# A change to a kernel

A Trainium2 kernel in Tile. Each change is traced through the code before it is run; then its result is given, and at the end why.

## The inputs

From the reference program:

~~~python
D_MODEL = 1024
BATCH = 1
SEQ = 1024
DEPTH = 2
GRID_W = 64
CHUNK = 128
Q_BLOCK = 128
D_A = D_MODEL // 2
H_A = 8
HD_A = D_A // H_A
D_B = D_MODEL // 2
HEAD_DIM = 64
H_B = D_B // HEAD_DIM
KV_HEADS = 2
Q_PER_KV = H_B // KV_HEADS
D_KV = KV_HEADS * HEAD_DIM
ROPE_AXIS_DIM = HEAD_DIM // 2
ROPE_THETA = 10000.0
EPS = 1e-6
SPLITS = (D_A, D_A, D_A, D_B, D_KV, D_KV, D_B)
D_IN = sum(SPLITS)
D_MIX = D_A + D_B
DEPTH_2 = 1
N_MIXERS = 4
NORM_EPS = 1e-6
GLA_HEADS = 4
GLA_DK = D_MODEL // 2
GLA_DV = D_MODEL
GLA_RANK = 16
GLA_TAU = 16.0
GLA_CHUNK = 64
GLA_IN = 2 * GLA_DK + 2 * GLA_DV + GLA_RANK
RWKV_HEAD = 64
RWKV_HEADS = D_MODEL // RWKV_HEAD
RWKV_DECAY_RANK = 64
RWKV_A_RANK = 64
RWKV_GATE_RANK = 128
RWKV_GN_EPS = 64e-5
RWKV_SHIFT_MIXES = 6
SB_HEADS = 16
SB_HEAD_DIM = D_MODEL // SB_HEADS
SB_BLOCK = 128
ML_HEADS = 4
ML_DK = D_MODEL // 2
ML_DV = D_MODEL
ML_CHUNK = 64
ML_IN = 2 * ML_DK + 2 * ML_DV + 2 * ML_HEADS
FFN_DIM = 2816
CONV_WIDTH = 3
def setup_inputs(seed=0):
    out = dict(first_inputs(seed))
    for name, value in second_inputs(seed + 1).items():
        if name != "x":
            out[name + "_2"] = value
    return out
def setup_inputs(seed=0):
    import zlib
    import numpy as np
    out = dict(_drawn_inputs(seed))
    spreads = {}
    factors = {'ln_a_b': 2.915,
     'q_norm_g': 8.0,
     'k_norm_g': 8.0,
     'l0_norm1_2': 3.939,
     'l0_gla_b_alpha_2': 3.648,
     'l0_gla_out_norm_2': 8.0,
     'l0_norm2_2': 6.1,
     'l0_ffn_conv_b_2': 6.28,
     'final_norm_2': 2.891}
    for name, (base, spread) in spreads.items():
        noise = np.random.default_rng([zlib.crc32(name.encode()), seed]).standard_normal(out[name].shape)
        drawn = base * np.exp(spread * noise) if base else spread * noise
        out[name] = jnp.asarray(drawn.astype(out[name].dtype))
    for name, factor in factors.items():
        out[name] = (out[name] * factor).astype(out[name].dtype)
    return out
~~~

## The kernel

This version passes the check below. Parts that the changes do not touch are left out, as marked.

~~~python
from contextlib import ExitStack
import numpy as np
import concourse.bass as bass
import concourse.tile as tile
from concourse import mybir
F32 = mybir.dt.float32
F32R = mybir.dt.float32r
U32 = mybir.dt.uint32
AF = mybir.ActivationFunctionType
ALU = mybir.AluOpType
AX = mybir.AxisListType
PSUM = bass.MemoryType.PSUM
DRAM = bass.MemoryType.DRAM
EPS = 1e-6
NT = 8
KT = 8
FT = 22
N_WARM = 20
def build(tc, a):
    nc = tc.nc
    seq = [0]
    def T(pool, shape, tag, dt=F32, bufs=None):
        seq[0] += 1
        return pool.tile(shape, dt, tag=tag, name=f"{tag}_{seq[0]}", bufs=bufs)
    def opened(stack, name, side="left"):
        return stack.enter_context(tc.tile_pool(name=name, bufs=1, side=side, reuse_waits="tile"))
    def opened_psum(stack, name):
        return stack.enter_context(tc.tile_pool(name=name, bufs=1, space=PSUM, reuse_waits="tile"))
    def tt(out, in0, in1, op, eng=None):
        (eng or nc.vector).tensor_tensor(out=out, in0=in0, in1=in1, op=op)
    def stt(out, in0, scalar, in1, op0, op1):
        nc.vector.scalar_tensor_tensor(out=out, in0=in0, scalar=scalar, in1=in1, op0=op0, op1=op1)
    def mm(out, lhsT, rhs, start, stop):
        nc.tensor.matmul(out, lhsT, rhs, start=start, stop=stop)
    def act(out, in_, func, **kw):
        nc.scalar.activation(out=out, in_=in_, func=func, **kw)
    def load(out, in_):
        nc.sync.dma_start(out=out, in_=in_)
    def split(hi, lo, src, on_act=False):
        if on_act:
            nc.scalar.copy(hi, src)
        else:
            nc.vector.tensor_copy(hi, src)
        tt(lo, src, hi, ALU.subtract)
    top = ExitStack()
    top.enter_context(tc.manual_schedule(engines={mybir.EngineType.PE}))
    cst = opened(top, "cst")
    dram = top.enter_context(tc.tile_pool(name="dram", bufs=1, space=DRAM))
    ident = T(cst, [128, 128], "ident")
    load(ident, a["cst"][:, 0:128])
    identr = T(cst, [128, 128], "identr", F32R)
    nc.vector.tensor_copy(identr, ident)
    nhalf = T(cst, [128, 8], "nhalf")
    nc.vector.memset(nhalf, -0.5)
    def rstd_of(ss, n=1):
        v = T(cst, [128, n], f"ve{n}", bufs=4)
        nc.vector.tensor_scalar(out=v, in0=ss, scalar1=EPS, scalar2=None, op0=ALU.add)
        r = T(cst, [128, n], f"rs{n}", bufs=4)
        tt(r, v, nhalf[:, 0:n], ALU.pow, nc.gpsimd)
        return r
    def bcast(p, src, n, tag, bufs=1):
        t = T(p, [128, n], tag, bufs=bufs)
        load(t, src.broadcast_to([128, n]))
        return t
    xpool = opened(top, "xpool")
    def big(dt=F32R):
        return T(xpool, [128, 8192], "X", dt, bufs=2)
    def hT_half():
        return big().rearrange("p (s k t) -> p s k t", s=2, k=KT)
    class Weights:
        def __init__(self, names, p, p5, n5):
            self.p, self.p5, self.n5 = p, p5, n5
            self.chunks = [a[m][i] for m in names for i in range(a[m].shape[0])]
            self.done = []
            self.at = 0
        def get(self, n=1, ahead=4, on_act=False):
            i, self.at = self.at, self.at + n
            self.fill(ahead, on_act)
            return self.done[i:i + n]
        def fill(self, ahead, on_act=False):
            while len(self.done) < min(self.at + ahead, len(self.chunks)):
                i = len(self.done)
                raw = T(self.p, [128, 1024], "raw", bufs=2)
                load(raw, self.chunks[i])
                if i < self.n5 and (i - self.n5) % 8 > 2:
                    w = T(self.p5, [128, 2, 1024], "w5", F32R, bufs=5)
                else:
                    w = T(self.p, [128, 2, 1024], "w", F32R, bufs=3)
                split(w[:, 0], w[:, 1], raw, on_act)
                self.done.append(w)
    def to_T(src, dst, c0, ps_pool, n, k0=0):
        for j in range(0, n, 4):
            ps = T(ps_pool, [128, 4, 128], "tr", bufs=2)
            for k in range(4):
                nc.tensor.transpose(ps[:, k], src[:, (j + k) * 128:(j + k + 1) * 128], ident)
            split(dst[:, 0, k0 + j:k0 + j + 4, c0:c0 + 128],
                  dst[:, 1, k0 + j:k0 + j + 4, c0:c0 + 128], ps, on_act=True)
    def norm_scale(xt, xn, g):
        ss = T(cst, [128, 1], "ss", bufs=4)
        act(xn, xt, AF.Square, scale=1.0 / 32, accum_out=ss)
        r = rstd_of(ss)
        stt(xn, xt, r, g, ALU.mult, ALU.mult)
    def steps3(ps, L, R, ks, first, last):
        for k in ks:
            mm(ps, L(k, 0), R(k, 0), k == first, False)
            mm(ps, L(k, 0), R(k, 1), False, False)
            mm(ps, L(k, 1), R(k, 0), False, k == last)
    def mm3(ps, L, R, n):
        steps3(ps, L, R, range(n), 0, n - 1)
    def stat(hT, t):
        h, c = hT[t // 4], (t % 4) * 128
        return lambda k, s: h[:, s, k, c:c + 128]
    def wcols(ws, ncol):
        per = 1024 // ncol
        v = [w.rearrange("p s (k c) -> p s k c", c=ncol) for w in ws]
        return lambda k, s: v[k // per][:, s, k % per, :]
    def tok(src, t):
        return src[t * 128:(t + 1) * 128, :]
    class Norms:
        def __init__(self, src, g, tile, ps_pool, ahead=2):
            self.src, self.g, self.tile, self.ps, self.ahead = src, g, tile, ps_pool, ahead
            self.raw, self.ready, self.at, self.hT = [], [], 0, None
        def fetch(self):
            xt = self.tile("xt")
            load(xt, tok(self.src, len(self.raw)))
            self.raw.append(xt)
        def start(self):
            t = len(self.ready)
            if t < NT:
                if t == len(self.raw):
                    self.fetch()
                xn = self.tile("xn")
                norm_scale(self.raw[t], xn, self.g)
                self.ready.append(xn)
        def next(self):
            if self.at == NT:
                return
            if self.hT is None:
                self.hT = [hT_half(), hT_half()]
            while len(self.ready) < min(NT, self.at + self.ahead):
                self.start()
            t, self.at = self.at, self.at + 1
            to_T(self.ready[t], self.hT[t // 4], (t % 4) * 128, self.ps, KT)
            self.start()
    x_cur = a["x"]
    sW = ExitStack()
    pW = opened(top, "pW")
    W = Weights(["w_in0", "w_out0", "w_in1", "w_out1", "gla_w_in", "gla_w_out", "w_up", "w_down"],
                pW, opened(sW, "pW5"), 94)
    g_pre = T(cst, [128, 1024], "gpre")
    for l in range(2):
        sP = ExitStack()
        psL = opened_psum(sP, f"psA{l}")
        def tr(dt=F32):
            return T(psL, [128, 4, 128], "tr", dt, bufs=2)
        x_new = T(dram, [1024, 1024], f"x{l}")
        q_d = T(dram, [1024, 512], f"q{l}")
        y_d = T(dram, [1024, 512], f"y{l}")
        gb_d = T(dram, [512, 1024], f"gb{l}")
        sE = ExitStack()
        pE = opened(sE, f"pE{l}", "right")
        vn = [T(pE, [128, NT, 512], f"vn{s}", F32R) for s in range(2)]
        sN = ExitStack()
        pN = opened(sN, f"pN{l}", "right")
        norms = Norms(x_cur, g_pre, lambda tag: T(pN, [128, 1024], tag, bufs=2), psL)
        if l == 0:
            norms.fetch()
            load(g_pre, a["pre_g"][0:1, :].broadcast_to([128, 1024]))
            warm = tr()
            for _ in range(N_WARM):
                mm(warm[:, 0], ident, ident, True, True)
            norms.start()
            ws = W.get(4, 0, True)
            norms.start()
        else:
            ws = W.get(4)
        norms.next()
        hT = norms.hT
        lng = bcast(pE, a["ln_a_g"][l:l + 1, :], 512, "lng")
        lnb = bcast(pE, a["ln_a_b"][l:l + 1, :], 512, "lnb")
        sb = T(pE, [128, 8], "sb")
        load(sb, a["sb"][l])
        def token_block(ws, ncol, use, after=None, mid=None):
            for t in range(NT):
                ps = T(psL, [128, 512], "mm", bufs=6)[:, 0:ncol]
                for ks in (range(0, 4), range(4, KT)):
                    steps3(ps, stat(hT, t), wcols(ws, ncol), ks, 0, KT - 1)
                    if mid is not None and ks[0] == 0:
                        mid(t)
                use(t, ps)
                if after is not None:
                    after(t)
        def use_v(t, ps):
            st = T(pE, [128, 6], "bn", bufs=2)
            nc.vector.bn_stats(out=st, in_=ps)
            mv = T(pE, [128, 2], "mv", bufs=2)
            nc.vector.bn_aggr(out=mv, in_=st)
            r = rstd_of(mv[:, 1:2])
            v1 = T(pE, [128, 512], "t1", bufs=4)
            stt(v1, ps, mv[:, 0:1], lng, ALU.subtract, ALU.mult)
            stt(v1, v1, r, lnb, ALU.mult, ALU.add)
            split(vn[0][:, t], vn[1][:, t], v1, on_act=True)
        token_block(ws, 512, use_v, lambda t: norms.next(), lambda t: t == 0 and norms.next())
        sN.close()
        sY = ExitStack()
        pY = opened(sY, f"pY{l}", "right")
        yA = T(pY, [128, NT, 512], "yA")
        wsT = W.get()[0]
        def spatial(h):
            ps = T(psL, [128, 512], "mm", bufs=6)
            mm3(ps, lambda k, s: wsT[:, s, h * 128:h * 128 + 128],
                lambda k, s: vn[s][:, :, h * 64:h * 64 + 64], 1)
            act(yA[:, :, h * 64:h * 64 + 64], ps.rearrange("p (c d) -> p c d", d=64),
                AF.Identity, bias=sb[:, h:h + 1])
        late = []
        def use_g(t, ps):
            th = T(pE, [128, 512], "t1", bufs=4)
            act(th, ps, AF.Tanh, scale=0.5)
            stt(th, th, 1.0, ps, ALU.add, ALU.mult)
            late.append((t, th))
            if t >= 1:
                while late:
                    i, x = late.pop(0)
                    stt(yA[:, i], x, 0.5, yA[:, i], ALU.mult, ALU.mult)
        def after_g(t):
            if t == 0:
                for h in range(8):
                    spatial(h)
        token_block(W.get(4), 512, use_g, after_g)
        def use_u(t, ps):
            tt(yA[:, t], ps, yA[:, t], ALU.mult)
            load(tok(y_d, t), yA[:, t])
        token_block(W.get(4), 512, use_u)
        sY.close()
        sE.close()
        sR = ExitStack()
        pR = opened(sR, f"pR{l}", "right")
        Kst = T(pR, [128, 2, 2, 1024], "K", F32R)
        V = T(pR, [128, NT, 2, 192], "V", F32R)
        sT_ = ExitStack()
        pT = opened(sT_, f"pT{l}", "right")
        cs = T(pT, [128, 2, NT, 64], "cs")
        load(cs, a["rope"])
        tab = T(pT, [128, 2, 2, NT, 64], "tab")
        for i, (nm, sc) in enumerate((("q_norm_g", 0.125), ("k_norm_g", 1.0))):
            g = bcast(pT, a[nm][l:l + 1, :], 64, "g64")
            gsw = T(pT, [128, 64], "gsw")
            gv, sv = (x.rearrange("p (b u i) -> p b u i", u=2, i=16) for x in (g, gsw))
            for u in range(2):
                nc.vector.tensor_copy(sv[:, :, u], gv[:, :, 1 - u])
            for j, x in enumerate((g, gsw)):
                stt(tab[:, i, j], cs[:, j], sc, x.unsqueeze(1).broadcast_to([128, NT, 64]), ALU.mult, ALU.mult)
        def rope(dst, ps, n, i, t):
            sq = T(pT, [128, n * 64], f"sq{n}", bufs=2)
            act(sq, ps, AF.Square, scale=0.125)
            hv = lambda x: x.rearrange("p (h d) -> p h d", d=64)
            s = T(pT, [128, n], f"s{n}", bufs=2)
            nc.vector.tensor_reduce(out=s, in_=hv(sq), axis=AX.X, op=ALU.add)
            r = rstd_of(s, n)
            qn = T(pT, [128, n * 64], f"qn{n}", bufs=2)
            tt(hv(qn), hv(ps), r.unsqueeze(2).broadcast_to([128, n, 64]), ALU.mult)
            tt(hv(dst), hv(qn), tab[:, i, 0, t].unsqueeze(1).broadcast_to([128, n, 64]), ALU.mult)
            w4 = lambda x: x.rearrange("p (h b u i) -> p h b u i", b=2, u=2, i=16)
            st4 = tab[:, i, 1, t].rearrange("p (b u i) -> p b u i", u=2, i=16)
            for u in range(2):
                tt(w4(sq)[:, :, :, u, :], w4(qn)[:, :, :, 1 - u, :],
                   st4[:, :, u, :].unsqueeze(1).broadcast_to([128, n, 2, 16]), ALU.mult, nc.gpsimd)
            tt(dst, dst, sq, ALU.add)
        def use_q(t, ps):
            qr = T(pT, [128, 512], "t1", bufs=2)
            rope(qr, ps, 8, 0, t)
            load(tok(q_d, t), qr)
        token_block(W.get(4), 512, use_q)
        kds = {}
        def use_kv(t, ps):
            vv = ps[:, 128:256].rearrange("p (v d) -> p v d", d=64)
            nc.scalar.copy(V[:, t, :, 0:64], vv)
            tt(V[:, t, :, 64:128], vv, V[:, t, :, 0:64], ALU.subtract)
            nc.scalar.copy(V[:, t, :, 128:192], V[:, t, :, 0:64])
            kr = T(pT, [128, 128], "kr", bufs=2)
            rope(kr, ps[:, 0:128], 2, 1, t)
            kd = kds[t] = T(pT, [128, 2, 2, 2, 64], "kd", F32R, bufs=3)
            kb = kr.rearrange("p (v d) -> p v d", d=64).unsqueeze(2).broadcast_to([128, 2, 2, 64])
            nc.vector.tensor_copy(kd[:, 0], kb)
            tt(kd[:, 1], kb, kd[:, 0], ALU.subtract)
        def turn_k(t):
            kd = kds.pop(t)
            pk = tr(F32R)
            for s in range(2):
                for v in range(2):
                    nc.tensor.transpose(pk[:, s * 2 + v], kd[:, s, v].rearrange("p e d -> p (e d)"), identr)
            nc.scalar.copy(Kst[:, :, :, t * 128:t * 128 + 128], pk.rearrange("p (s v) t -> p s v t", s=2))
        token_block(W.get(2), 256, use_kv, lambda t: turn_k(t - 2) if t >= 2 else None)
        ws = W.get(4)
        for hf in range(2):
            for j in range(4):
                ps = T(psL, [128, 512], "mm", bufs=6)
                mm3(ps, wcols(ws[j:j + 1], 128), lambda k, s: hT[hf][:, s, k, :], KT)
                th = T(pT, [128, 512], "t1", bufs=2)
                act(th, ps, AF.Tanh, scale=0.5)
                stt(th, th, 1.0, ps, ALU.add, ALU.mult)
                load(gb_d[j * 128:(j + 1) * 128, hf * 512:hf * 512 + 512], th)
                if kds:
                    turn_k(min(kds))
        sT_.close()
        sP.close()
        sB = ExitStack()
        psL = opened_psum(sB, f"psB{l}")
        pB = opened(sB, f"pB{l}", "right")
        pQ = opened(sB, f"pQ{l}", "right")
        g_post = bcast(cst, a["post_g"][l:l + 1, :], 1024, "gpost")
        g_pre = bcast(cst, a["pre_g"][1:2, :] if l == 0 else a["norm1"], 1024, "gpre")
        XB = big(F32).rearrange("p (u k) -> p u k", u=8)
        XA = big().rearrange("p (u s k h t) -> p u s k h t", u=8, s=2, k=2, h=2)
        qf, ya = XB[:, 7, 0:512], XB[:, 7, 512:1024]
        count = [0, 0]
        qss, qTs, Ps, gbs, pos, yTs = {}, {}, {}, {}, {}, {}
        def prep_load(qt):
            load(qf, tok(q_d, qt))
            gbs[qt] = T(pB, [128, 4, 128], "gb", bufs=2)
            load(gbs[qt], gb_d[:, qt * 128:qt * 128 + 128].rearrange("(j p) t -> p j t", p=128))
            qs = qss[qt] = T(pQ, [128, 8, 2, 64], "qs", F32R)
            split(qs[:, :, 0], qs[:, :, 1], qf.rearrange("p (h d) -> p h d", d=64))
        def prep_turn(g):
            qt, kv = divmod(g, 2)
            qT = qTs[g] = T(pQ, [128, 4, 128], "qT", F32R, bufs=2)
            pq = tr(F32R)
            for k in range(4):
                nc.tensor.transpose(pq[:, k], qss[qt][:, 4 * kv + k].rearrange("p s d -> p (s d)"), identr)
            nc.scalar.copy(qT, pq)
        def scores(g):
            qt, kv = divmod(g, 2)
            sm = T(pQ, [128, 4], "sm", bufs=3)
            P = {}
            for hh in (0, 2, 1, 3):
                ps = T(psL, [128, 1024], "S", bufs=2)
                for c in range(2):
                    for s in range(2):
                        mm(ps[:, 512 * c:512 * c + 512], qTs[g][:, hh],
                           Kst[:, s, kv, 512 * c:512 * c + 512], s == 0, s == 1)
                    if c == 0:
                        yield
                nm = T(pQ, [128, 1], "nm", bufs=4)
                nc.vector.reduce_max(out=nm, in_=ps, axis=AX.X, negate=True)
                P[hh] = XB[:, count[1] % 7]
                count[1] += 1
                act(P[hh], ps, AF.Exp, bias=nm, accum_out=sm[:, hh:hh + 1])
                if hh == 3:
                    ri = T(pQ, [128, 4], "ri", bufs=3)
                    nc.vector.reciprocal(ri, sm)
                    rb = T(pQ, [128, 4, 64], "rb")
                    nc.vector.tensor_copy(rb, ri.unsqueeze(2).broadcast_to([128, 4, 64]))
                    Ps[g] = P, rb
                yield
        def turn(g, u):
            qt, kv = divmod(g, 2)
            P, rb = Ps[g]
            pr, k2 = divmod(u, 4)
            ptr = tr().rearrange("p (k e) t -> p k e t", k=2)
            for k in range(2):
                for e in range(2):
                    kt = 2 * k2 + k
                    nc.tensor.transpose(ptr[:, k, e], P[pr + 2 * e][:, kt * 128:kt * 128 + 128], ident)
            PT = XA[:, count[0] % 8]
            count[0] += 1
            split(PT[:, 0], PT[:, 1], ptr, on_act=True)
            return PT
        def gate(g):
            qt, kv = divmod(g, 2)
            rb = Ps[g][1]
            pr_ = tr()[:, 0:2]
            for j in range(2):
                nc.tensor.transpose(pr_[:, j], rb[:, 2 * j:2 * j + 2].rearrange("p h d -> p (h d)"), ident)
            gr = gbs[qt][:, 2 * kv:2 * kv + 2]
            stt(gr, gr, 0.5, pr_, ALU.mult, ALU.mult)
        def attend(g, u, PT):
            qt, kv = divmod(g, 2)
            pr, k2 = divmod(u, 4)
            if k2 == 0:
                pos[pr] = T(psL, [128, 512], "po", bufs=1)[:, 0:256]
            po = pos[pr]
            for k in range(2):
                kt = 2 * k2 + k
                for s in range(2):
                    mm(po, V[:, kt, kv, pr * 64:pr * 64 + 128], PT[:, s, k].rearrange("p h t -> p (h t)"),
                       kt == 0 and s == 0, kt == 7 and s == 1)
            if k2 == 3:
                mine, other = slice(64 * pr, 64 * pr + 64), slice(64 - 64 * pr, 128 - 64 * pr)
                ol = T(pB, [128, 256], "ol")
                nc.scalar.copy(ol[mine], po[other])
                tt(ol[mine], po[mine], ol[mine], ALU.add)
                gr = gbs[qt][mine, 2 * kv:2 * kv + 2]
                tt(gr, ol[mine].rearrange("p (j t) -> p j t", j=2), gr, ALU.mult)
                if kv == 1 and pr == 1:
                    yb = yTs[qt, 1] = T(pB, [128, 2, 4, 128], "yb", F32R)
                    split(yb[:, 0], yb[:, 1], gbs.pop(qt), on_act=True)
        def turn_ya(qt):
            load(ya, tok(y_d, qt))
            yTs[qt, 0] = T(pB, [128, 2, 4, 128], "ya", F32R)
            to_T(ya, yTs[qt, 0], 0, psL, 4)
        def project(qt):
            xt = T(pB, [128, 1024], "xt")
            load(xt, tok(x_cur, qt))
            tmp = T(pB, [128, 1024], "tmp")
            ss = T(cst, [128, 2], "ss2", bufs=2)
            for c in range(2):
                ps = T(psL, [128, 512], "o", bufs=1)
                for k in range(KT):
                    steps3(ps, lambda k, s: yTs[qt, k // 4][:, s, k % 4, :], wcols(wo[4 * c:4 * c + 4], 512),
                           [k], 0, KT - 1)
                    if k < KT - 1:
                        yield
                sl = slice(512 * c, 512 * c + 512)
                act(tmp[:, sl], ps, AF.Square, scale=1.0 / 32, accum_out=ss[:, c:c + 1])
                tt(tmp[:, sl], ps, g_post[:, sl], ALU.mult)
                if c == 1:
                    s = T(cst, [128, 1], "ss", bufs=4)
                    tt(s, ss[:, 0:1], ss[:, 1:2], ALU.add)
                    r = rstd_of(s)
                    stt(xt, tmp, r, xt, ALU.mult, ALU.add)
                    load(tok(x_new, qt), xt)
                yield
        wo = W.get(8)
        prep_load(0)
        prep_turn(0)
        prep_turn(1)
        for _ in scores(0):
            pass
        lag, proj, queue = [], None, []
        for g in range(2 * NT):
            qt, kv = divmod(g, 2)
            nxt = scores(g + 1) if g + 1 < 2 * NT else iter(())
            if kv == 0 and qt + 1 < NT:
                prep_load(qt + 1)
            for u in range(8):
                PT = turn(g, u)
                next(nxt, None)
                if u == 1:
                    gate(g)
                if u == 5 and g + 2 < 2 * NT:
                    prep_turn(g + 2)
                if kv == 0 and u == 2 and qt > 0:
                    queue.append(project(qt - 1))
                if queue and next(queue[0], 0) == 0:
                    queue.pop(0)
                    if queue:
                        next(queue[0])
                if kv == 1 and u == 7:
                    turn_ya(qt)
                lag.append((g, u, PT))
                if len(lag) > 2:
                    attend(*lag.pop(0))
        queue.append(project(NT - 1))
        while lag:
            attend(*lag.pop(0))
        for p in queue:
            for _ in p:
                pass
        sB.close()
        sR.close()
        x_cur = x_new
    x_new = T(dram, [1024, 1024], "xg")
    y_d = T(dram, [1024, 1024], "yg")
    sH = ExitStack()
    pY = opened(sH, "pY", "right")
    yTs = {0: [T(pY, [128, 2, 4, 128], f"yT{j}", F32R) for j in range(2)]}
    sG = ExitStack()
    pG = opened(sG, "pG", "right")
    pG4 = opened(sG, "pG4", "right")
    psG = opened_psum(sG, "psG")
    aT = T(pG, [33, 1024], "aT")
    nc.vector.memset(aT[32:33], 1.0)
    wup = T(pG, [33, 512], "wup")
    load(wup, a["w_alpha_up"])
    tri = T(pG, [128, 128], "tri")
    load(tri, a["cst"][:, 128:256])
    mask = T(pG, [128, 128], "mask")
    load(mask, a["cst"][:, 256:384])
    was = T(pG, [128, 1536], "kk", F32R)[:, 0:1024].rearrange("p (k c) -> p k c", k=8)
    def f4(dt=F32):
        return T(pG4, [128, NT, 128], "f4", dt, bufs=5)
    norms = Norms(x_cur, g_pre, lambda tag: f4().rearrange("p t i -> p (t i)"), psG)
    norms.start()
    norms.start()
    on = bcast(cst, a["gla_out_norm"], 1024, "gpost")
    def gmm(n=512):
        return T(psG, [128, 512], "mm", bufs=2)[:, 0:n]
    def split_alpha():
        wal = f4()
        load(wal, a["w_alpha_down"])
        nc.vector.tensor_copy(was, wal)
        tt(was[:, :, 16:32], wal[:, :, 16:32], was[:, :, 0:16], ALU.subtract)
    def alpha_low():
        for hf in range(2):
            ps = gmm()
            for k in range(KT):
                for s in range(2):
                    mm(ps, was[:, k], hT[hf][:, s, k, :], k == 0 and s == 0, k == KT - 1 and s == 1)
            nc.scalar.copy(aT[0:32, hf * 512:hf * 512 + 512], ps[0:32])
    def log_decay(h):
        z = T(psG, [128, NT, 128], "big")
        for t in range(NT):
            mm(z[:, t], aT[:, t * 128:t * 128 + 128], wup[:, h * 128:h * 128 + 128], True, True)
        la = f4()
        act(la, z, AF.Abs)
        act(la, la, AF.Exp, scale=-1.0)
        act(la, la, AF.Ln, bias=1.0)
        stt(la, z, 0.0, la, ALU.min, ALU.subtract)
        return la
    ch = lambda x: x.rearrange("p t (c i) -> p t c i", c=2)
    def decays(la):
        bT = T(psG, [128, NT, 128], "big")
        for i in range(NT):
            mm(bT[:, i], la[:, i], tri, True, True)
        eb, enb, ek = f4(), f4(), f4()
        act(enb, bT, AF.Exp, scale=-1.0)
        bl = T(pG, [128, NT, 2, 1], "bl")
        nc.vector.tensor_copy(bl, ch(bT)[:, :, :, 63:64])
        tt(ch(ek), bl.broadcast_to([128, NT, 2, 64]), ch(bT), ALU.subtract)
        act(ek, ek, AF.Exp)
        act(eb, bT, AF.Exp)
        eA = T(pG, [128, NT, 1], "eA")
        eB = T(pG, [128, NT, 1], "eB")
        eAB = T(pG, [128, NT, 1], "eAB")
        nc.vector.tensor_copy(eA, eb[:, :, 63:64])
        nc.vector.tensor_copy(eB, eb[:, :, 127:128])
        tt(eAB, eA, eB, ALU.mult)
        return eb, enb, ek, eA, eB, eAB
    def chunks(h, v, rs, kT, sT, q128, eAB):
        S = None
        for t in range(NT):
# ... lines 532 to 538 left out
            if t < NT - 1:
# ... lines 540 to 544 left out
                S = Sn
            ss = T(cst, [128, 1], "ss", bufs=4)
            y = T(pG, [128, 256], "y", bufs=2)
            act(y, po, AF.Square, scale=1.0 / 16, accum_out=ss)
            r = rstd_of(ss)
            stt(y, po, r, on[:, h * 256:h * 256 + 256], ALU.mult, ALU.mult)
            stt(y, y, 0.5, rs[t], ALU.mult, ALU.mult)
            load(y_d[t * 128:t * 128 + 128, h * 256:h * 256 + 256], y)
            yield
    ws = W.get(2, 6)
    split_alpha()
    norms.next()
    norms.next()
    hT = norms.hT
    for h in range(4):
        if h:
            ws = W.get(2, 6)
            la = log_decay(h)
        v = []
        for t in range(NT):
            if h == 0 and t == 6:
                alpha_low()
                la = log_decay(0)
            ps = gmm(256)
            mm3(ps, stat(hT, t), wcols(ws, 256), KT)
            v.append(T(pG, [128, 256], "v", bufs=8))
            nc.scalar.copy(v[t], ps)
            if h == 0:
                norms.next()
            elif t == 3:
                dec = decays(la)
        if h == 0:
            dec = decays(la)
        eb, enb, ek, eA, eB, eAB = dec
        kk = T(pG, [128, 1536], "kk").rearrange("p (t c i) -> p t c i", t=NT, c=3)
        ke = f4()
        ws = W.get(1, 6)
        for hf in range(2):
            ps = gmm().rearrange("p (t i) -> p t i", t=4)
            mm3(ps.rearrange("p t i -> p (t i)"), wcols(ws, 128), lambda k, s: hT[hf][:, s, k, :], KT)
# ... lines 585 to 592 left out
        ws = W.get(1, 6)
        for hf in range(2):
# ... lines 595 to 608 left out
        ws = W.get(2, 6)
        for t in range(NT):
# ... lines 611 to 625 left out
            elif t > 1:
                next(run)
            if h == 3 and t == 4:
                y0 = f4().rearrange("p t i -> p (t i)")
                load(y0, tok(y_d, 0))
            elif h == 3 and t > 5:
                to_T(y0[:, 512 * (t - 6):], yTs[0][t - 6], 0, psG, 4)
    sG.close()
    pH = opened(sH, "pH", "right")
    psH = opened_psum(sH, "psH")
    g_pre = bcast(cst, a["norm2"], 1024, "gpre")
    hT = [hT_half(), hT_half()]
    wo = W.get(8, 0)
    def turn_y(t):
        y = yrs.pop(t)
        yTs[t] = [T(pH, [128, 2, 4, 128], f"yT{j}", F32R, bufs=2) for j in range(2)]
        for j in range(2):
            to_T(y[:, 512 * j:], yTs[t][j], 0, psH, 4)
            yield
    def turn_x(t):
        xn = T(pH, [128, 1024], "xn", bufs=3)
        norm_scale(xts.pop(t), xn, g_pre)
        for j in (0, 4):
            to_T(xn[:, 128 * j:], hT[t // 4], (t % 4) * 128, psH, 4, j)
            yield
# ... lines 651 to 658 left out
        xt = xts[t] = T(pH, [128, 1024], "xt", bufs=3)
# ... lines 660 to 672 left out
    xn = T(cst, [128, 1024], "gpost")
# ... lines 674 to 676 left out
    x_cur = x_new
# ... lines 678 to 687 left out
    cv = {}
    def up_mm(ps, w, hf):
        mm3(ps[:, 512 * hf:512 * hf + 512], w, lambda k, s: hT[hf][:, s, k, :], KT)
    def up_use(n, ps):
        i, g = divmod(n, 2)
        j = i + FT * g
        c = cv[g] = T(pU, [128, 1024], f"c{g}")
        act(c, ps, AF.Identity, scale=cw[:, j, 2:3], bias=cb[:, j:j + 1])
        stt(c[:, 1:], ps[:, :1023], cw[:, j, 1:2], c[:, 1:], ALU.mult, ALU.add)
        stt(c[:, 2:], ps[:, :1022], cw[:, j, 0:1], c[:, 2:], ALU.mult, ALU.add)
        if g == 1:
            th = T(pU, [128, 1024], "th")
            act(th, cv[0], AF.Tanh, scale=0.5)
            stt(th, th, 1.0, cv[0], ALU.add, ALU.mult)
            stt(gs[:, i], th, 0.5, cv[1], ALU.mult, ALU.mult)
    def gsplit(n):
        gT = gX[:, n % 4]
        split(gT[:, 0], gT[:, 1], gs[:, n % FT])
        return gT
    first = [(wcols(W.get(1, 2), 128), T(psU, [128, 1024], "u", bufs=3)) for _ in range(3)]
    for hf in range(2):
        for n, (w, ps) in enumerate(first):
            up_mm(ps, w, hf)
            if hf == 0 and n == 1:
                to_T(xn, hT[1], 384, psU, KT)
            if hf == 1:
                up_use(n, ps)
    for n in range(3, 2 * FT):
        w = wcols(W.get(1, 2), 128)
        ps = T(psU, [128, 1024], "u", bufs=3)
        up_mm(ps, w, 0)
        if n == 2 * FT - 1:
            gX = big().rearrange("p (u s k) -> p u s k", u=4, s=2)
            gTs = [gsplit(k) for k in range(2)]
        up_mm(ps, w, 1)
        up_use(n, ps)
    sU.close()
    sD = ExitStack()
    pD = opened(sD, "pD", "right")
    psD = opened_psum(sD, "psD")
    acc = big(F32).rearrange("p (t c) -> p t c", t=NT)
    load(acc, x_cur.rearrange("(t p) c -> p t c", p=128))
    gf = bcast(cst, a["final_norm"], 1024, "gpre")
    n = 0
    last = 4
    ssd = T(pD, [128, 2, NT], "ssd")
    def finish(t):
        ss = T(cst, [128, 1], "ss", bufs=4)
        tt(ss, ssd[:, 0, t:t + 1], ssd[:, 1, t:t + 1], ALU.add)
        r = rstd_of(ss)
        stt(acc[:, t], acc[:, t], r, gf, ALU.mult, ALU.mult)
        load(tok(a["out"], t), acc[:, t])
    for c in range(2):
        ps = [T(psD, [128, 512], "d", bufs=8) for t in range(NT)]
        gT, ww = {}, {}
        def down(t, ks):
            steps3(ps[t], lambda k, s: gT[k][:, s, t * 128:t * 128 + 128], lambda k, s: ww[k][:, s], ks, 0, FT - 1)
# ... lines 745 to 769 left out
def _rope_tables():
    inv = np.float32(10000.0) ** (-np.arange(0, 32, 2, dtype=np.float32) / np.float32(32))
    s = np.arange(1024)
    row, col = (s // 64).astype(np.float32), (s % 64).astype(np.float32)
    ar, ac = row[:, None] * inv[None, :], col[:, None] * inv[None, :]
    cos = np.concatenate([np.cos(ar), np.cos(ar), np.cos(ac), np.cos(ac)], 1)
    sin = np.concatenate([-np.sin(ar), np.sin(ar), -np.sin(ac), np.sin(ac)], 1)
    t = np.stack([cos, sin]).astype(np.float32).reshape(2, 8, 128, 64)
    return np.ascontiguousarray(t.transpose(2, 0, 1, 3))
def _constants():
    i = np.arange(128)
    same = (i[:, None] // 64) == (i[None, :] // 64)
    le = i[:, None] <= i[None, :]
    return np.concatenate([np.eye(128), (same & le) / 16.0, le], 1).astype(np.float32)
def _cols(w, n):
    k, c = w.shape[0] // 128, w.shape[1] // n
    per = 1024 // n
    return w.reshape(k // per, per, 128, c, n).transpose(3, 0, 2, 1, 4).reshape(c * (k // per), 128, 1024)
def pack(inputs):
    f = {k: np.asarray(v) for k, v in inputs.items()
         if not k.startswith(("l1_", "l2_", "l3_"))}
    d = {"x": f["x"][0], "cst": _constants(), "rope": _rope_tables()}
    for n in ("pre_g", "post_g", "ln_a_g", "ln_a_b", "q_norm_g", "k_norm_g"):
        d[n] = f[n]
    d["sb"] = f["spatial_b"].transpose(0, 2, 1)
    for l in range(2):
        w = f["w_in"][l]
        u, v, g, q, k, vv, gb = np.split(w, [512, 1024, 1536, 2048, 2176, 2304], axis=1)
        ws = f["spatial_w"][l].transpose(2, 0, 1).reshape(1, 128, 1024)
        d[f"w_in{l}"] = np.concatenate([_cols(v, 512), ws, _cols(g, 512), _cols(u, 512), _cols(q, 512),
                                        _cols(w[:, 2048:2304], 256), _cols(gb, 128)])
        d[f"w_out{l}"] = _cols(f["w_out"][l], 512)
    w = f["l0_gla_w_in_2"]
    parts = []
    for h in range(4):
        parts += [_cols(w[:, 1024 + 256 * h:1280 + 256 * h], 256), _cols(w[:, 512 + 128 * h:640 + 128 * h], 128),
                  _cols(w[:, 128 * h:128 * h + 128], 128), _cols(w[:, 2048 + 256 * h:2304 + 256 * h], 256)]
    d["gla_w_in"] = np.concatenate(parts)
    down = w[:, 3072:3088].reshape(8, 128, 16).transpose(1, 0, 2)
    d["w_alpha_down"] = np.concatenate([down, down, np.zeros((128, 8, 96), np.float32)], 2)
    up = f["l0_gla_w_alpha_up_2"]
    d["w_alpha_up"] = np.concatenate([up, up, f["l0_gla_b_alpha_2"][None]])
# ... lines 812 to 822 left out
def kernel(**inputs):
    import concourse.bacc as _bacc
    from concourse.bass_utils import run_bass_kernel_spmd as _run
    nc = _bacc.Bacc("TRN2", target_bir_lowering=False, num_devices=1)
    arrays = pack(inputs)
    aps = {k: nc.dram_tensor(k, v.shape, mybir.dt.from_np(v.dtype), kind="ExternalInput").ap()
           for k, v in arrays.items()}
    aps["out"] = nc.dram_tensor("out", (1024, 1024), F32, kind="ExternalOutput").ap()
    with tile.TileContext(nc) as tc:
        build(tc, aps)
    r = _run(nc, [arrays], core_ids=[0])
    return r.results[0]["out"][None]
~~~

## The check

Each version is built for the chip and then run in the instruction-level simulator with its race detector on. The run must end, and the outputs must be finite and agree with the reference within bounds. A version can fail by a data race, a semaphore race, a deadlock, NaN or inf, wrong values, a read of memory that it has not written, or a refusal by the build. The simulator fills memory that was never written with NaN and refuses most reads of bytes that still belong to an earlier tile. Tile gives a tile its slot at its first write; tiles of one tag take their slots in the order in which the code first writes them, while other ready work may be reordered; a deadlock over slots is found when the kernel is built.

## Change 1, to the kernel above

~~~diff
--- before.py
+++ after.py
@@ -95,9 +95,9 @@
                 nc.tensor.transpose(ps[:, k], src[:, (j + k) * 128:(j + k + 1) * 128], ident)
             split(dst[:, 0, k0 + j:k0 + j + 4, c0:c0 + 128],
                   dst[:, 1, k0 + j:k0 + j + 4, c0:c0 + 128], ps, on_act=True)
-    def norm_scale(xt, xn, g):
+    def norm_scale(xt, xn, g, junk=None):
         ss = T(cst, [128, 1], "ss", bufs=4)
-        act(xn, xt, AF.Square, scale=1.0 / 32, accum_out=ss)
+        act(xn if junk is None else junk, xt, AF.Square, scale=1.0 / 32, accum_out=ss)
         r = rstd_of(ss)
         stt(xn, xt, r, g, ALU.mult, ALU.mult)
     def steps3(ps, L, R, ks, first, last):
@@ -117,30 +117,34 @@
     def tok(src, t):
         return src[t * 128:(t + 1) * 128, :]
     class Norms:
-        def __init__(self, src, g, tile, ps_pool, ahead=2):
+        def __init__(self, src, g, tile=None, ps_pool=None, ahead=2):
             self.src, self.g, self.tile, self.ps, self.ahead = src, g, tile, ps_pool, ahead
-            self.raw, self.ready, self.at, self.hT = [], [], 0, None
-        def fetch(self):
-            xt = self.tile("xt")
+            self.raw, self.ready, self.at, self.hT = [], [], 0, []
+        def fetch(self, xt=None):
+            xt = self.tile("xt") if xt is None else xt
             load(xt, tok(self.src, len(self.raw)))
             self.raw.append(xt)
-        def start(self):
+        def start(self, xn=None, junk=None):
             t = len(self.ready)
             if t < NT:
                 if t == len(self.raw):
                     self.fetch()
-                xn = self.tile("xn")
-                norm_scale(self.raw[t], xn, self.g)
+                xn = self.tile("xn") if xn is None else xn
+                norm_scale(self.raw[t], xn, self.g, junk)
                 self.ready.append(xn)
+        def turn(self, j):
+            if self.at % 4 == 0 and j == 0:
+                self.hT.append(hT_half())
+            t = self.at
+            to_T(self.ready[t][:, 512 * j:], self.hT[t // 4], (t % 4) * 128, self.ps, 4, 4 * j)
+            self.at += j
         def next(self):
             if self.at == NT:
                 return
-            if self.hT is None:
-                self.hT = [hT_half(), hT_half()]
             while len(self.ready) < min(NT, self.at + self.ahead):
                 self.start()
-            t, self.at = self.at, self.at + 1
-            to_T(self.ready[t], self.hT[t // 4], (t % 4) * 128, self.ps, KT)
+            self.turn(0)
+            self.turn(1)
             self.start()
     x_cur = a["x"]
     sW = ExitStack()
@@ -148,6 +152,7 @@
     W = Weights(["w_in0", "w_out0", "w_in1", "w_out1", "gla_w_in", "gla_w_out", "w_up", "w_down"],
                 pW, opened(sW, "pW5"), 94)
     g_pre = T(cst, [128, 1024], "gpre")
+    norms = Norms(x_cur, g_pre)
     for l in range(2):
         sP = ExitStack()
         psL = opened_psum(sP, f"psA{l}")
@@ -162,7 +167,7 @@
         vn = [T(pE, [128, NT, 512], f"vn{s}", F32R) for s in range(2)]
         sN = ExitStack()
         pN = opened(sN, f"pN{l}", "right")
-        norms = Norms(x_cur, g_pre, lambda tag: T(pN, [128, 1024], tag, bufs=2), psL)
+        norms.tile, norms.ps = lambda tag: T(pN, [128, 1024], tag, bufs=2), psL
         if l == 0:
             norms.fetch()
             load(g_pre, a["pre_g"][0:1, :].broadcast_to([128, 1024]))
@@ -172,9 +177,9 @@
             norms.start()
             ws = W.get(4, 0, True)
             norms.start()
+            norms.next()
         else:
             ws = W.get(4)
-        norms.next()
         hT = norms.hT
         lng = bcast(pE, a["ln_a_g"][l:l + 1, :], 512, "lng")
         lnb = bcast(pE, a["ln_a_b"][l:l + 1, :], 512, "lnb")
@@ -200,7 +205,7 @@
             stt(v1, ps, mv[:, 0:1], lng, ALU.subtract, ALU.mult)
             stt(v1, v1, r, lnb, ALU.mult, ALU.add)
             split(vn[0][:, t], vn[1][:, t], v1, on_act=True)
-        token_block(ws, 512, use_v, lambda t: norms.next(), lambda t: t == 0 and norms.next())
+        token_block(ws, 512, use_v, lambda t: t >= l and norms.next(), lambda t: l == t == 0 and norms.next())
         sN.close()
         sY = ExitStack()
         pY = opened(sY, f"pY{l}", "right")
@@ -218,12 +223,12 @@
             act(th, ps, AF.Tanh, scale=0.5)
             stt(th, th, 1.0, ps, ALU.add, ALU.mult)
             late.append((t, th))
-            if t >= 1:
+            if t >= 2:
                 while late:
                     i, x = late.pop(0)
                     stt(yA[:, i], x, 0.5, yA[:, i], ALU.mult, ALU.mult)
         def after_g(t):
-            if t == 0:
+            if t == 1:
                 for h in range(8):
                     spatial(h)
         token_block(W.get(4), 512, use_g, after_g)
@@ -234,15 +239,15 @@
         sY.close()
         sE.close()
         sR = ExitStack()
-        pR = opened(sR, f"pR{l}", "right")
+        pR = opened(sR, f"pR{l}")
         Kst = T(pR, [128, 2, 2, 1024], "K", F32R)
         V = T(pR, [128, NT, 2, 192], "V", F32R)
         sT_ = ExitStack()
         pT = opened(sT_, f"pT{l}", "right")
-        cs = T(pT, [128, 2, NT, 64], "cs")
+        cs = T(cst, [128, 1024], "gpost").rearrange("p (j t d) -> p j t d", j=2, t=NT)
         load(cs, a["rope"])
         tab = T(pT, [128, 2, 2, NT, 64], "tab")
-        for i, (nm, sc) in enumerate((("q_norm_g", 0.125), ("k_norm_g", 1.0))):
+        for i, nm, sc in ((1, "k_norm_g", 1.0), (0, "q_norm_g", 0.125)):
             g = bcast(pT, a[nm][l:l + 1, :], 64, "g64")
             gsw = T(pT, [128, 64], "gsw")
             gv, sv = (x.rearrange("p (b u i) -> p b u i", u=2, i=16) for x in (g, gsw))
@@ -251,7 +256,7 @@
             for j, x in enumerate((g, gsw)):
                 stt(tab[:, i, j], cs[:, j], sc, x.unsqueeze(1).broadcast_to([128, NT, 64]), ALU.mult, ALU.mult)
         def rope(dst, ps, n, i, t):
-            sq = T(pT, [128, n * 64], f"sq{n}", bufs=2)
+            sq = T(pT, [128, n * 64], f"sq{n}", bufs=n // 4 or 1)
             act(sq, ps, AF.Square, scale=0.125)
             hv = lambda x: x.rearrange("p (h d) -> p h d", d=64)
             s = T(pT, [128, n], f"s{n}", bufs=2)
@@ -266,42 +271,60 @@
                 tt(w4(sq)[:, :, :, u, :], w4(qn)[:, :, :, 1 - u, :],
                    st4[:, :, u, :].unsqueeze(1).broadcast_to([128, n, 2, 16]), ALU.mult, nc.gpsimd)
             tt(dst, dst, sq, ALU.add)
-        def use_q(t, ps):
-            qr = T(pT, [128, 512], "t1", bufs=2)
-            rope(qr, ps, 8, 0, t)
-            load(tok(q_d, t), qr)
-        token_block(W.get(4), 512, use_q)
         kds = {}
         def use_kv(t, ps):
             vv = ps[:, 128:256].rearrange("p (v d) -> p v d", d=64)
             nc.scalar.copy(V[:, t, :, 0:64], vv)
             tt(V[:, t, :, 64:128], vv, V[:, t, :, 0:64], ALU.subtract)
             nc.scalar.copy(V[:, t, :, 128:192], V[:, t, :, 0:64])
-            kr = T(pT, [128, 128], "kr", bufs=2)
+            kr = T(pT, [128, 128], "kr")
             rope(kr, ps[:, 0:128], 2, 1, t)
-            kd = kds[t] = T(pT, [128, 2, 2, 2, 64], "kd", F32R, bufs=3)
-            kb = kr.rearrange("p (v d) -> p v d", d=64).unsqueeze(2).broadcast_to([128, 2, 2, 64])
-            nc.vector.tensor_copy(kd[:, 0], kb)
-            tt(kd[:, 1], kb, kd[:, 0], ALU.subtract)
+            kd = kds[t] = T(pT, [128, 2, 128], "kd", F32R, bufs=3)
+            split(kd[:, 0], kd[:, 1], kr)
         def turn_k(t):
             kd = kds.pop(t)
-            pk = tr(F32R)
+            pk = tr(F32R)[:, 0:2]
             for s in range(2):
-                for v in range(2):
-                    nc.tensor.transpose(pk[:, s * 2 + v], kd[:, s, v].rearrange("p e d -> p (e d)"), identr)
-            nc.scalar.copy(Kst[:, :, :, t * 128:t * 128 + 128], pk.rearrange("p (s v) t -> p s v t", s=2))
+                nc.tensor.transpose(pk[:, s], kd[:, s], identr)
+            for v in range(2):
+                for e in range(2):
+                    nc.scalar.copy(Kst[64 * e:64 * e + 64, :, v, t * 128:t * 128 + 128], pk[64 * v:64 * v + 64])
         token_block(W.get(2), 256, use_kv, lambda t: turn_k(t - 2) if t >= 2 else None)
+        qTs, qss = {}, {}
+        def use_q(t, ps):
+            qr = T(pT, [128, 512], "t1", bufs=2)
+            rope(qr, ps, 8, 0, t)
+            if t == 0:
+                qss[0] = T(pT, [128, 8, 2, 64], "qs", F32R)
+                split_q(0, qr)
+            else:
+                load(tok(q_d, t), qr)
+        def split_q(qt, q):
+            split(qss[qt][:, :, 0], qss[qt][:, :, 1], q.rearrange("p (h d) -> p h d", d=64))
+        def prep_turn(g):
+            qt, kv = divmod(g, 2)
+            qT = qTs[g] = T(pR, [128, 4, 128], "qT", F32R, bufs=2)
+            pq = tr(F32R)
+            for k in range(4):
+                nc.tensor.transpose(pq[:, k], qss[qt][:, 4 * kv + k].rearrange("p s d -> p (s d)"), identr)
+            nc.scalar.copy(qT, pq)
+        token_block(W.get(4), 512, use_q, lambda t: kds and turn_k(min(kds)))
         ws = W.get(4)
-        for hf in range(2):
-            for j in range(4):
-                ps = T(psL, [128, 512], "mm", bufs=6)
-                mm3(ps, wcols(ws[j:j + 1], 128), lambda k, s: hT[hf][:, s, k, :], KT)
-                th = T(pT, [128, 512], "t1", bufs=2)
-                act(th, ps, AF.Tanh, scale=0.5)
-                stt(th, th, 1.0, ps, ALU.add, ALU.mult)
-                load(gb_d[j * 128:(j + 1) * 128, hf * 512:hf * 512 + 512], th)
-                if kds:
-                    turn_k(min(kds))
+        def gate_b(u, ps, th):
+            hf, j = 1 - u // 4, u % 4
+            for k in range(0, KT, 2):
+                steps3(ps, wcols(ws[j:j + 1], 128), lambda k, s: hT[hf][:, s, k, :], range(k, k + 2), 0, KT - 1)
+                if k < KT - 2:
+                    yield
+            act(th, ps, AF.Tanh, scale=0.5)
+            stt(th, th, 1.0, ps, ALU.add, ALU.mult)
+            load(gb_d[j * 128:(j + 1) * 128, hf * 512:hf * 512 + 512], th)
+            yield
+        for u in range(6):
+            for _ in gate_b(u, T(psL, [128, 512], "mm", bufs=6), T(pT, [128, 512], "t1", bufs=2)):
+                pass
+            if u in (1, 2):
+                prep_turn(u - 1)
         sT_.close()
         sP.close()
         sB = ExitStack()
@@ -310,24 +333,20 @@
         pQ = opened(sB, f"pQ{l}", "right")
         g_post = bcast(cst, a["post_g"][l:l + 1, :], 1024, "gpost")
         g_pre = bcast(cst, a["pre_g"][1:2, :] if l == 0 else a["norm1"], 1024, "gpre")
+        XA = big().rearrange("p (u s k h t) -> p u s k h t", u=8, s=2, k=2, h=2)
         XB = big(F32).rearrange("p (u k) -> p u k", u=8)
-        XA = big().rearrange("p (u s k h t) -> p u s k h t", u=8, s=2, k=2, h=2)
         qf, ya = XB[:, 7, 0:512], XB[:, 7, 512:1024]
         count = [0, 0]
-        qss, qTs, Ps, gbs, pos, yTs = {}, {}, {}, {}, {}, {}
+        Ps, gbs, pos, yTs = {}, {}, {}, {}
         def prep_load(qt):
-            load(qf, tok(q_d, qt))
             gbs[qt] = T(pB, [128, 4, 128], "gb", bufs=2)
-            load(gbs[qt], gb_d[:, qt * 128:qt * 128 + 128].rearrange("(j p) t -> p j t", p=128))
-            qs = qss[qt] = T(pQ, [128, 8, 2, 64], "qs", F32R)
-            split(qs[:, :, 0], qs[:, :, 1], qf.rearrange("p (h d) -> p h d", d=64))
-        def prep_turn(g):
-            qt, kv = divmod(g, 2)
-            qT = qTs[g] = T(pQ, [128, 4, 128], "qT", F32R, bufs=2)
-            pq = tr(F32R)
-            for k in range(4):
-                nc.tensor.transpose(pq[:, k], qss[qt][:, 4 * kv + k].rearrange("p s d -> p (s d)"), identr)
-            nc.scalar.copy(qT, pq)
+            for j in (0, 2):
+                load(gbs[qt][:, j:j + 2], gb_d[128 * j:128 * j + 256, qt * 128:qt * 128 + 128]
+                     .rearrange("(j p) t -> p j t", p=128))
+            if qt:
+                load(qf, tok(q_d, qt))
+                qss[qt] = T(pQ, [128, 8, 2, 64], "qs", F32R)
+                split_q(qt, qf)
         def scores(g):
             qt, kv = divmod(g, 2)
             sm = T(pQ, [128, 4], "sm", bufs=3)
@@ -420,18 +439,21 @@
                     stt(xt, tmp, r, xt, ALU.mult, ALU.add)
                     load(tok(x_new, qt), xt)
                 yield
-        wo = W.get(8)
+        wo = W.get(8, 0)
         prep_load(0)
-        prep_turn(0)
-        prep_turn(1)
-        for _ in scores(0):
-            pass
-        lag, proj, queue = [], None, []
+        units = [gate_b(6, T(psL, [128, 512], "o", bufs=1), T(pB, [128, 1024], "xt")[:, 0:512]),
+                 gate_b(7, T(psL, [128, 512], "po", bufs=1), T(pB, [128, 1024], "tmp")[:, 0:512])]
+        for i, _ in enumerate(scores(0)):
+            next(units[i // 4])
+        norms = Norms(x_new, g_pre, ps_pool=psL)
+        lag, queue = [], []
         for g in range(2 * NT):
             qt, kv = divmod(g, 2)
             nxt = scores(g + 1) if g + 1 < 2 * NT else iter(())
             if kv == 0 and qt + 1 < NT:
                 prep_load(qt + 1)
+            if g == 2 * NT - 1:
+                W.fill(4, True)
             for u in range(8):
                 PT = turn(g, u)
                 next(nxt, None)
@@ -450,12 +472,18 @@
                 lag.append((g, u, PT))
                 if len(lag) > 2:
                     attend(*lag.pop(0))
+                if g == 2 * NT - 1 and u in (1, 3, 5):
+                    i = u // 2 + 1
+                    norms.fetch(XB[:, i])
+                    norms.start(XB[:, i], XB[:, 3 if i < 3 else 4])
         queue.append(project(NT - 1))
         while lag:
             attend(*lag.pop(0))
         for p in queue:
-            for _ in p:
-                pass
+            for i in range(16):
+                if p is queue[-1] and i % 2 == 0 and i < 12:
+                    norms.turn(i // 2 % 2)
+                next(p, None)
         sB.close()
         sR.close()
         x_cur = x_new
@@ -479,9 +507,7 @@
     was = T(pG, [128, 1536], "kk", F32R)[:, 0:1024].rearrange("p (k c) -> p k c", k=8)
     def f4(dt=F32):
         return T(pG4, [128, NT, 128], "f4", dt, bufs=5)
-    norms = Norms(x_cur, g_pre, lambda tag: f4().rearrange("p t i -> p (t i)"), psG)
-    norms.start()
-    norms.start()
+    norms.tile, norms.ps = lambda tag: f4().rearrange("p t i -> p (t i)"), psG
     on = bcast(cst, a["gla_out_norm"], 1024, "gpost")
     def gmm(n=512):
         return T(psG, [128, 512], "mm", bufs=2)[:, 0:n]
@@ -553,8 +579,6 @@
             yield
     ws = W.get(2, 6)
     split_alpha()
-    norms.next()
-    norms.next()
     hT = norms.hT
     for h in range(4):
         if h:
@@ -569,9 +593,9 @@
             mm3(ps, stat(hT, t), wcols(ws, 256), KT)
             v.append(T(pG, [128, 256], "v", bufs=8))
             nc.scalar.copy(v[t], ps)
-            if h == 0:
+            if h == 0 and t:
                 norms.next()
-            elif t == 3:
+            elif h and t == 3:
                 dec = decays(la)
         if h == 0:
             dec = decays(la)
~~~

### Trace

1. The diff, hunk by hunk.
 - `norm_scale`: optional `junk` destination for the Square.
 - `Norms`: `hT` becomes a list that `turn(j)` appends to; half-tile turns; one object per layer, made ahead.
 - `token_block(ws, 512, use_v, ...)`: the `next` calls now depend on `l`.
 - `use_g`/`after_g`: spatial moves from t=0 to t=1.
 - `pR` goes to the left side; `cs` takes tag `gpost`; k tables come before q.
 - `sq2`, `kr` get one buffer; `kd` shrinks to [128,2,128]; `turn_k` makes four copies.
 - kv block precedes the q block; `qss[0]`, `qT` (now in `pR`) are made in phase A.
 - `gate_b` replaces the gate loop; units 6 and 7 move into phase B on `o` and `po`.
 - `XA` is created before `XB`; `prep_load` loads `gb` in two halves.
 - Layer end: `W.fill`, early norms in `XB`, turns in the drain.
 - GLA: the norms calls start later.

2. Norm turns. In layer 0, `next` runs before the block, at mid of t=0, then after each t, so tile t is turned before use. For layer 1, the drain turns at i=0,2,4,6,8,10 with j=0,1,0,1,0,1, so `at`=3. `t >= l` then turns 3 after t=1, 4 after t=2 (appending `hT[1]`), and 7 after t=5. Each precedes its reader. In GLA, `h == 0 and t` turns 3 after t=1 and 7 after t=5, and `alpha_low` sits at t=6. In order.

3. Early norms in `XB`: do they overwrite a live `P`? Scores g use counts 4g to 4g+3 mod 7. For g=15 that is 60..63, giving 4,5,6,0; g=14 has 0,1,2,3. The norms write 1,2,3, all last read at `turn(14,7)`. Junk 4 is used at u=5, and slot 4 is P[0], read through u=3. Rows 0..2 of `x_new` were stored by projects finished by g=8. No live data is lost.

4. The drain: `project` yields 16 times (8 per c), and 16 `next` calls reach the final store. `project(6)` has used 14 calls (six at g=14, eight at g=15), so two remain. Complete.

5. Space in phase A, `pR`+`pT`. Before: 28672 + 34432 = 63104. After: `pR` is 16384+12288+4096 = 32768. `pT` is tab 8192, g64/gsw 512, sq8 4096, sq2 512, s 128, qn 5120, t1 4096, kr 512, kd 3072, qs 4096 = 30336. The sum is 63104 again. Phase B moves `qT` (4096) from `pQ` to `pR`, total unchanged. On the left side `pR` sits above `pW5` and is popped first. Fits if the former version did.

6. `turn_k`: `pk` rows are v*64+d, and `Kst[64e:64e+64, :, v, ...]` takes `pk[64v:...]`. ScalarE reads PSUM; both sides have 64 partitions from 0 or 64, as with `ol[mine]` and `po[other]`. K comes out duplicated over e as before.

7. Slots of `X` in phase B. `XB` is first written by the Exp in `scores(0)`; `XA` at `turn(0,0)`. `gate_b` takes hf=1 for u=0..3, so `hT[1]` is released first and `XB` can take its slot while units 6 and 7 still read `hT[0]`. With slots drawn from whatever is free, no cycle follows.

8. Weight order. Which chunks does the kv block now get? `Weights` hands out chunks in stored order. `pack` concatenates `_cols(v, 512), ws, _cols(g, 512), _cols(u, 512), _cols(q, 512), _cols(w[:, 2048:2304], 256), _cols(gb, 128)`: counts 4,1,4,4,4,2,4. This line is printed, and no hunk touches it. After v, ws, g and u (13 chunks) the new code calls `W.get(2)` for `use_kv`, receiving chunks 13 and 14, the first two q chunks. Then `W.get(4)` for q takes 15..18: two q chunks and the two kv chunks. Shapes agree ([128,2,1024] viewed at 256 or 512), so nothing refuses. K, V and Q are all built from wrong weights: finite but wrong.

9. The moved gate units. Who writes `gb_d` before `prep_load(0)` reads it? The loop `for u in range(6)` runs `gate_b` 0..5: hf=1 with j=0..3, then hf=0 with j=0 and 1. Columns 0..511 are thus stored only for rows 0..255. Unit 6 is hf=0, j=2 (rows 256..383, columns 0..511); unit 7 is j=3 (rows 384..511).

10. Phase B then runs `prep_load(0)`, whose second load (j=2) reads `gb_d[256:512, 0:128]` into `gbs[0][:, 2:4]`. Only afterwards come `units = [...]` and `next(units[i // 4])`. Unit 6's store is emitted at its fourth `next` (i=3), unit 7's at i=7. In code order the read precedes both writes, so tracked dependencies give write-after-read: the stores wait for the load, never the reverse. Could another writer cover the region? `gb_d` is a new DRAM tile `gb{l}` whose only writer is `gate_b`. None does.

11. Consequence: in layer 0 that load reads 256 rows by 128 columns of never-written DRAM. The simulator holds NaN there. `gate(1)` multiplies `gbs[0][:, 2:4]` (kv=1) and `attend` carries it into `yb`, so `project(0)` depends on what this load reads. The split into two loads does not help, since no later reload of `gbs[0]` exists.

12. Remaining places. `q_d` row block 0 is neither written nor read (`if qt:`), so consistent. `W.get(8, 0)` requests eight `w` and `w5` tiles while `ws[2]`, `ws[3]` are still wanted; their last readers are units 6 and 7, which need nothing from `wo`. `qTs[0]`, `qTs[1]` are written at u=1,2 from `qss[0]` before `sT_` closes. `use_g` holds at most three `t1` of four. PSUM in phase B stays at 4+2+1+1 banks.

13. Weighing. Two certain faults stand. The stale weight order gives wrong numbers but would only appear in the final comparison. The load of unwritten `gb_d` rows comes at the opening of layer 0's phase B and holds on every schedule, so it should be met first. It may be reported as NaN, but its nature is a read of memory never written. The forecast is a failure of that kind.

Verdict before the run: it reads memory that it has not written, or goes out of bounds (chance of passing: 2 in 100).

### Result

The version produced NaN or inf.

~~~text
NonfiniteError: gb0_8_84 has 32768 nan elements, 100%
~~~

## Trying a fix

Steps 10 and 11 hold: `gb0_8` is `gb_d` of layer 0, and 32768 is 256 rows by 128 columns, the `j` = 2 load. `prep_load(0)` must follow both `units`. Step 8's fault also needs mending: `pack` must put the two kv chunks before q's four.

~~~diff
--- before.py
+++ after.py
@@ -441,9 +441,9 @@
                 yield
         wo = W.get(8, 0)
-        prep_load(0)
         units = [gate_b(6, T(psL, [128, 512], "o", bufs=1), T(pB, [128, 1024], "xt")[:, 0:512]),
                  gate_b(7, T(psL, [128, 512], "po", bufs=1), T(pB, [128, 1024], "tmp")[:, 0:512])]
         for i, _ in enumerate(scores(0)):
             next(units[i // 4])
+        prep_load(0)
         norms = Norms(x_new, g_pre, ps_pool=psL)
         lag, queue = [], []
@@ -821,6 +821,6 @@
         u, v, g, q, k, vv, gb = np.split(w, [512, 1024, 1536, 2048, 2176, 2304], axis=1)
         ws = f["spatial_w"][l].transpose(2, 0, 1).reshape(1, 128, 1024)
-        d[f"w_in{l}"] = np.concatenate([_cols(v, 512), ws, _cols(g, 512), _cols(u, 512), _cols(q, 512),
-                                        _cols(w[:, 2048:2304], 256), _cols(gb, 128)])
+        d[f"w_in{l}"] = np.concatenate([_cols(v, 512), ws, _cols(g, 512), _cols(u, 512),
+                                        _cols(w[:, 2048:2304], 256), _cols(q, 512), _cols(gb, 128)])
         d[f"w_out{l}"] = _cols(f["w_out"][l], 512)
     w = f["l0_gla_w_in_2"]
~~~

`scores(0)` yields eight times, so both units finish their four steps and store before `prep_load(0)` reads; `gate(0)` and `gate(1)` come later. For `qt` = 0 the call touches neither `qf` nor `qss`. The new chunk counts 4, 1, 4, 4, 2, 4, 4 match the calls, and no tile or byte is added. What remains is an ordering fault that the NaN hid, above all around `X` and the weights held over into phase B. A pass is likely. Chance of passing: 85 in 100.

The patched version passed the check.

The pass confirms that the load behind both units and the repacked weights are together sound in the simulator; the patched version was not run on a chip. The `pack` hunk was not tested alone, so its need rests on step 8's count. The patch cures the fault and gives up no part of the change: units 6 and 7 stay in phase B. Only the early place of the first `gb` loads in code order is lost.

## Why change 1 failed

The deciding rule comes from the code and Tile's dependency tracking: a load emitted before its producer's store is ordered ahead of it. In the passing kernel all eight gate units ran before `prep_load(0)`, and the calls drew q before kv as `pack` stored them.

A chip would be harmed: by the code, the gate would take whatever the DRAM held, never the computed values (not run).

The trace in hindsight. The forecast named the real cause; the message files it as NaN, which steps 11 and 13 allowed for. Steps 9 and 10 decided it: their chunks, rows and order of calls recount correctly.

Step 3 holds a false detail and step 12 a loose one. Step 12: "`W.get(8, 0)` requests eight `w` and `w5` tiles" is right for the tiles handed out, not for those newly allocated. The preceding `W.get(4)` brings `at` to 23 and, with ahead=4, fills 27 chunks; `W.get(8, 0)` brings `at` to 31 and fills only chunks 27 to 30, four new tiles. Step 3: slots 1, 2 and 3 are not "all last read at `turn(14,7)`"; slot 1 is `P[2]` of g=14, read only through `turn(14, 3)`, which is earlier, so the conclusion stands.

Step 7 rested on a guess about free slots ("With slots drawn from whatever is free"), and step 5 on the former version's fit; the run got past the build, where a deadlock over slots is found, so the fit and the absence of a cycle held.

Step 8's second fault is real in the printed code. The failing run stopped before showing it, and the patched version mends it together with the first, so no run shows it by itself.

To carry over. When producers of a DRAM tile are moved into a later phase, list which rows and columns are still stored before each load that reads them, in code order. When blocks that draw from a fixed weight stream are reordered, check the packing order as well.
